# A change to a kernel

A Trainium2 kernel in raw Bass. Each change is traced through the code before it is run; then its result is given, and at the end why.

## The inputs

From the reference program:

~~~python
D_MODEL = 1024
BATCH = 1
SEQ = 1024
DEPTH = 2
GRID_W = 64
CTX_LEN = 256
N_MIXERS = 4
MIX_CONV, MIX_NAT, MIX_MLA, MIX_FNET = 0, 1, 2, 3
N_MOD = 6
FFN_HIDDEN = -(-8 * D_MODEL // (3 * 256)) * 256
NA_HEADS = 16
NA_HEAD_DIM = D_MODEL // NA_HEADS
NA_WIN_ROWS = 8
NA_WIN_COLS = 16
MLA_HEADS = 16
MLA_Q_RANK = D_MODEL // 4
MLA_KV_RANK = D_MODEL // 4
MLA_NOPE = 64
MLA_ROPE = 32
MLA_V = 64
FNET_GROUPS = 4
ROPE_BASE = 10000.0
NORM_EPS = 1e-6
Q_BLOCK = 128
kernel_name = "hybrid_interleaved_diffusion_trunk"
_drawn_inputs = setup_inputs
def setup_inputs(seed: int = 0) -> dict:
    key = jax.random.key(seed)
    ks = iter(jax.random.split(key, 32))
    D, F = D_MODEL, FFN_HIDDEN
    n_conv = len(range(MIX_CONV, DEPTH, N_MIXERS))
    n_nat = len(range(MIX_NAT, DEPTH, N_MIXERS))
    n_mla = len(range(MIX_MLA, DEPTH, N_MIXERS))
    n_fnet = len(range(MIX_FNET, DEPTH, N_MIXERS))
    def nrm(shape, scale):
        return jax.random.normal(next(ks), shape, jnp.float32) * scale
    def gain(shape):
        return 1.0 + nrm(shape, 0.05)
    return {
        "x": nrm((BATCH, SEQ, D), 1.0),
        "c": nrm((BATCH, D), 1.0),
        "ctx": nrm((BATCH, CTX_LEN, D), 1.0),
        "c_ctx": nrm((D,), 1.0),
        "mod_w": nrm((DEPTH, D, N_MOD * D), 0.5 * D ** -0.5),
        "mod_b": nrm((DEPTH, N_MOD * D), 0.02),
        "mix_norm_g": gain((DEPTH, D)),
        "ffn_norm_g": gain((DEPTH, D)),
        "conv_w_in": nrm((n_conv, D, 3 * D), D ** -0.5),
        "conv_w": nrm((n_conv, 3, D), 3 ** -0.5),
        "conv_w_out": nrm((n_conv, D, D), D ** -0.5),
        "nat_w_qkv": nrm((n_nat, D, 3 * D), D ** -0.5),
        "nat_rpb": nrm((n_nat, NA_HEADS, 2 * NA_WIN_ROWS - 1, 2 * NA_WIN_COLS - 1), 0.1),
        "nat_w_o": nrm((n_nat, D, D), D ** -0.5),
        "mla_w_dq": nrm((n_mla, D, MLA_Q_RANK), D ** -0.5),
        "mla_q_norm_g": gain((n_mla, MLA_Q_RANK)),
        "mla_w_uq": nrm((n_mla, MLA_Q_RANK, MLA_HEADS * (MLA_NOPE + MLA_ROPE)), MLA_Q_RANK ** -0.5),
        "mla_w_dkv": nrm((n_mla, D, MLA_KV_RANK + MLA_ROPE), D ** -0.5),
        "mla_kv_norm_g": gain((n_mla, MLA_KV_RANK)),
        "mla_w_ukv": nrm((n_mla, MLA_KV_RANK, MLA_HEADS * (MLA_NOPE + MLA_V)), MLA_KV_RANK ** -0.5),
        "mla_w_o": nrm((n_mla, MLA_HEADS * MLA_V, D), (MLA_HEADS * MLA_V) ** -0.5),
        "fnet_w_o": nrm((n_fnet, D, D), D ** -0.5),
        "ffn_w_in": nrm((DEPTH, D, 2 * F), D ** -0.5),
        "ffn_w_out": nrm((DEPTH, F, D), F ** -0.5),
        "final_norm_g": gain((D,)),
    }
def setup_inputs(seed=0):
    import zlib
    import numpy as np
    out = dict(_drawn_inputs(seed))
    spreads = {}
    factors = {'ffn_norm_g': 2.804, 'nat_rpb': 45.414, 'ctx': 38.704, 'c_ctx': 8.0}
    for name, (base, spread) in spreads.items():
        noise = np.random.default_rng([zlib.crc32(name.encode()), seed]).standard_normal(out[name].shape)
        drawn = base * np.exp(spread * noise) if base else spread * noise
        out[name] = __import__('jax').numpy.asarray(drawn.astype(out[name].dtype))
    for name, factor in factors.items():
        out[name] = (out[name] * factor).astype(out[name].dtype)
    return out
~~~

## The kernel

This version passes the check below. Parts that the changes do not touch are left out, as marked.

~~~python
from contextlib import ExitStack
import concourse.bass as bass
from concourse import mybir
F32 = mybir.dt.float32
F32R = mybir.dt.float32r
ALU = mybir.AluOpType
ACT = mybir.ActivationFunctionType
P = 128
BANK = 512
N_MOD = 6
GRID_W = 64
WIN_ROWS, WIN_COLS = 8, 16
EPS = 1e-6
MASKED = -1e30
SLOTS = 4
COL_TILE = 32
MOD_SETS = 3
V_STAGES = 4
MORE_SETS = 3
# ... lines 20 to 25 left out
def trunk(nc, x_t, ctx_t, c_t, mod_panels, mod_rest, mod_bias, norm_gains, conv_panels, conv_taps, ffn_panels,
          v_panels, qk_panels, wo_panels, rpb_padded, out_t):
    D = x_t.shape[0] * x_t.shape[1]
    KB = D // P
    TL, TC = x_t.shape[2], ctx_t.shape[2]
    T = TL + TC
# ... lines 32 to 34 left out
    PAIRS = D // P
# ... lines 36 to 40 left out
    MODS = N_MOD * KB
    ROWS = TL // GRID_W
    assert P == 2 * DH == 2 * GRID_W and ROWS == 2 * WIN_ROWS and CTX_TILES == 2 and KB == 8
    with ExitStack() as ctx:
        top = [(nc.sbuf_base + 63) // 64 * 64]
        def place(name, shape, dtype, at=None):
            size = 4
            for n in shape[1:]:
                size *= n
            size = (size + 31) // 32 * 32
            if at is None:
                at = top[0]
                top[0] += size
            return nc.alloc_sbuf_tensor_at(name, shape, dtype, offset=at), at + size
# ... lines 55 to 57 left out
        residual = keep("residual", [P, KB, T])
# ... lines 59 to 62 left out
        w_hi = keep("w_hi", [P, SLOTS, KB, P], F32R)
        w_lo = keep("w_lo", [P, SLOTS, KB, P], F32R)
# ... lines 65 to 72 left out
        mod_acc, _ = place("mod_acc", [P, 2, GROUP_COLS], F32, w_lo_at)
# ... lines 74 to 76 left out
        modulation = keep("modulation", [P, 2 * MODS, 2])
        mod_bias_sb = keep("mod_bias_sb", [P, 2 * MODS])
# ... lines 79 to 90 left out
        roots = keep("roots", [P, 2, BANK // P])
        spare = top[0]
        mod_raw, _ = place("mod_raw", [P, MOD_SETS, SLOTS, D], F32, act_at + 8 * KB * T)
        mod_rows, _ = place("mod_rows", [P, 2, BANK], F32, scratch_at)
        sum_rows = padded[:, 0:BANK]
        centred = prod[:, 0:2 * BANK].rearrange("p (b n) -> p b n", b=2)
        rstd = gate
        stage_v_hi, _ = place("stage_v_hi", [P, V_STAGES, 2 * P], F32, scratch_at)
        stage_v_lo, _ = place("stage_v_lo", [P, V_STAGES, 2 * P], F32, scratch_at + 4 * T)
        weight_at = act_at + 8 * KB * T
        raw_end, w_hi_end, w_lo_end = (weight_at + n * SLOTS * 4 * D for n in (1, 2, 3))
# ... lines 102 to 107 stand in the diff
        probs, nxt = place("probs", [P, 4, KEYS_IN + GRID_W], F32, residual_at)
        pt_hi, nxt = place("pt_hi", [P, 9, 2 * P], F32R, nxt)
        pt_lo, nxt = place("pt_lo", [P, 9, 2 * P], F32R, nxt)
        neg_s, nxt = place("neg_s", [P, 2, KEYS_IN], F32, nxt)
        assert nxt <= act_at, (nxt, act_at)
        q_st, nxt = place("q_st", [P, 2, TL], F32R, raw_end - SPARE_SLOTS)
        assert nxt <= raw_end, (nxt, raw_end)
        bias_full, nxt = place("bias_full", [P, 2, 16, GRID_W], F32, w_hi_end - SPARE_SLOTS)
        assert nxt <= w_hi_end, (nxt, w_hi_end)
        stage_hi, nxt = place("stage_hi", [P, BANK], F32, w_lo_end - SPARE_SLOTS)
        stage_lo, nxt = place("stage_lo", [P, BANK], F32, nxt)
        o_st_hi, nxt = place("o_st_hi", [P, 2 * P], F32, nxt)
        o_st_lo, nxt = place("o_st_lo", [P, 2 * P], F32, nxt)
        o_sum, nxt = place("o_sum", [P, 2 * P], F32, nxt)
        o_half, nxt = place("o_half", [P, 2 * P], F32, nxt)
        assert nxt <= w_lo_end, (nxt, w_lo_end)
        k_hi, nxt = place("k_hi", [P, 2, T], F32R, scratch_at)
        k_lo, nxt = place("k_lo", [P, 2, T], F32R, nxt)
        bias_inner, nxt = place("bias_inner", [P, 2, NB, GRID_W], F32, nxt)
        assert nxt <= scratch_end, (nxt, scratch_end)
        zeros, _ = place("zeros", [P, TC], F32, silu_at)
        squares, _ = place("squares", [P, SLOTS, BANK], F32, spare)
        wo_squares, _ = place("wo_squares", [P, 2 * SLOTS, BANK], F32, scratch_at)
        MORE_COLS = MORE_BLOCKS * P
        more_acc, nxt = place("more_acc", [P, 2, MORE_COLS], F32, spare)
        more_row, nxt = place("more_row", [P, MORE_SETS, MORE_COLS], F32, nxt)
        more_end = nxt
        v_at = spare
        v_st, spare = place("v_st", [P, 2, TOK_TILES, P], F32R, spare)
# ... lines 137 to 142 left out
        KQ = KB // 2
        PLAIN = 4
# ... lines 145 to 166 left out
        part, nxt = place("part", [P, 5, BANK], F32, scratch_at + 8 * T)
# ... lines 168 to 171 left out
        SEVEN_BANKS = (0, 1, 2, 3, 4, 5, 1)
        psum = ctx.enter_context(nc.psum_tensor("psum", [P, 8, BANK], F32))
# ... lines 174 to 179 left out
        def sem(name):
            return ctx.enter_context(nc.semaphore(name))
# ... lines 182 to 187 left out
        lo_done = [sem(f"lo_done{s}") for s in range(SLOTS)]
# ... lines 189 to 197 left out
        class NormSems:
            def __init__(self, n):
# ... lines 200 to 205 left out
                self.hi = sem(f"hi{n}")
# ... lines 207 to 217 left out
        class MixSems:
            def __init__(self, n, conv):
# ... lines 220 to 228 left out
                self.hi = sem(f"prod_hi{n}")
                self.lo = sem(f"prod_lo{n}")
# ... lines 231 to 235 left out
        EARLY = {"ffn0": 1, "ffn1": 2}
        block_hi, block_lo, block_sum = sem("block_hi"), sem("block_lo"), sem("block_sum")
        product_done, partial_act, partial_dve = sem("product_done"), sem("partial_act"), sem("partial_dve")
        term_sum, term_hi, term_lo = sem("term_sum"), sem("term_hi"), sem("term_lo")
        v_ready, v_hi_done, v_lo_done = sem("v_ready"), sem("v_hi_done"), sem("v_lo_done")
        v_out = [sem(f"v_out{n}") for n in range(V_STAGES)]
# ... lines 242 to 248 stand in the diff
        v_in = [sem("v_in0"), sem("v_in1")]
        bias_rows_in = [sem("bias_rows_in0"), sem("bias_rows_in1")]
        attn_consts = sem("attn_consts")
        bias_masked, bias_done = sem("bias_masked"), sem("bias_done")
        s_ready, band_done, s_done = sem("s_ready"), sem("band_done"), sem("s_done")
# ... lines 254 to 257 left out
        y_ready, y_added = sem("y_ready"), sem("y_added")
# ... lines 259 to 261 left out
        ALL, LAT = token_tiles(T), token_tiles(TL)
        REV = LAT[::-1]
        MOD_STEPS = MODS // 2 // SLOTS
        MORE_GROUPS = (MODS - MOD_STEPS * SLOTS) // MORE_BLOCKS
        assert MOD_STEPS == 2 * len(ALL) and MOD_STEPS * SLOTS + MORE_GROUPS * MORE_BLOCKS == MODS and MORE_GROUPS + 2 == KB
# ... lines 267 to 275 left out
        assert MOD_GROUPS + 2 < HIDDEN and MOD_GROUPS * GROUP_BLOCKS == MODS
        base = {}
        filled = [0] * SLOTS
        for phase, times in (("conv", (KB,) * 4), ("ffn0", (HIDDEN,) * 3 + (0,)), ("v", (2,) * 4),
                             ("qk", (PAIRS, PAIRS, 0, 0)), ("wo", (2,) * 4), ("ffn1", (HIDDEN,) * 3 + (0,))):
            base[phase] = list(filled)
# ... lines 282 to 291 left out
        GROUPS = [OUTER, INNER, INNER, OUTER]
# ... lines 293 to 295 left out
        def pt_target(tensor, group):
            slots = [g[0] for g in group]
            if 5 in slots or 6 in slots:
                flat = tensor[:].rearrange("p s q -> p (s q)")
                start = slots[0] * 2 * P + (P if slots[0] == 6 else 0)
                return flat[:, start:start + 3 * P], 3 * P
            return tensor[:, slots[0]:slots[1] + 1:slots[1] - slots[0], :], 4 * P
        QK_TILES = [(0, *tile) for tile in LAT] + [(1, *tile) for tile in ALL]
# ... lines 304 to 310 stand in the diff
            assert sum(counts) == QK_MATMULS
# ... lines 312 to 317 stand in the diff
        V_ORDER = V_FIRST + [(1, t) for t in range(4, TOK_TILES)] + [(q, t) for q in (2, 3) for t in range(TOK_TILES)]
        V_SOON = V_ORDER.index((0, TOK_TILES - 1))
        V_BEHIND = {(1, 1): (0,), (1, 2): (1,), (1, 3): (2,), (1, 4): (3,), (1, 5): (4,), (1, 6): (5,), (1, 7): (6,),
                    (2, 0): (7,)}
        V_SPLITS = {3: 2, 6: 3}
        def kind_of(t0):
# ... lines 324 to 330 left out
        G_LO, G_HI, U_LO, U_HI = (raw[:, n // 2, (n % 2) * BANK:(n % 2 + 1) * BANK] for n in range(4))
# ... lines 332 to 338 left out
        def _(sp):
# ... lines 340 to 349 left out
            sp.dma_start(residual[:, :, 0:TL], x_t.rearrange("k p t -> p k t")).then_inc(x_in, 16)
            sp.dma_start(residual[:, :, TL:T], ctx_t.rearrange("k p t -> p k t")).then_inc(x_in, 16)
# ... lines 352 to 390 left out
            def load_rest(g, pair):
                at_least(sp, rest_acc, MORE_STEPS + GROUP_STEPS * g + 4 * (pair - 1))
                sp.dma_start(mod_in[pair % 2][:], mod_rest[g, 2 * pair:2 * pair + 2].rearrange("k p c -> p k c")
                             ).then_inc(mod_rows_in[pair % 2], 16)
            load_ffn0(0)
            load_ffn0(1)
            sp.wait_ge(hi_done[3], base["v"][3])
            sp.wait_ge(lo_done[3], base["v"][3])
# ... lines 399 to 418 left out
            for kb in range(KB):
                sp.dma_start(residual_dram[kb], residual[:, kb, 0:TL]).then_inc(residual_out, 16)
# ... lines 421 to 438 left out
            def store_qk(i, n):
                s, t0, tn = QK_TILES[n]
                sp.wait_ge(qk_lo_done, NQK * i + n + 1)
                for dram, stage in zip((q_dram, k_dram)[s], (stage_hi, stage_lo)):
                    sp.dma_start(dram[i, :, t0:t0 + tn], stage[:, 0:tn]).then_inc(qk_out, 16)
# ... lines 444 to 447 left out
            def load_heads(i, b):
                sp.wait_ge(qk_out, 32 * NQK * (i + 1))
                at_least(sp, s_ready, 16 * i + 8 * b - 8)
                for part in range(2):
                    sp.dma_start(q_st[part * DH:(part + 1) * DH, b].bitcast(F32),
                                 q_dram[part][i, b * DH:(b + 1) * DH, :]).then_inc(qk_in[b], 16)
                for part, dst in enumerate((k_hi, k_lo)):
                    for half in range(2):
                        sp.dma_start(dst[half * DH:(half + 1) * DH, b].bitcast(F32),
                                     k_dram[part][i, b * DH:(b + 1) * DH, :]).then_inc(qk_in[b], 16)
            def load_v(i, b):
                at_least(sp, pv_ready, 8 * i + 4 * b - 4)
                for part in range(2):
                    tiles = slice(part * TOK_TILES // 2, (part + 1) * TOK_TILES // 2)
                    sp.dma_start(v_st[:, b, tiles].bitcast(F32),
                                 v_dram[2 * i + b, :, tiles].rearrange("p t n d -> p t (n d)")).then_inc(v_in[b], 16)
            def store_o(i, u):
                h0, q0 = DH * (u // 4), 4 * (u % 4) * GRID_W
                sp.wait_ge(o_lo_done, UNITS * i + u + 1)
                for dram, stage in zip(o_dram, (o_st_hi, o_st_lo)):
                    sp.dma_start(dram[i, h0:h0 + DH, q0:q0 + 2 * P], stage[h0:h0 + DH, :]).then_inc(o_out, 16)
# ... lines 469 to 475 stand in the diff
            sp.wait_ge(v_ready, 4 * TOK_TILES)
            load_bias(0, 0)
            load_bias(0, 1)
            for n in range(NQK):
                store_qk(0, n)
            for n in range(V_STAGES):
                sp.wait_ge(v_out[n], 32 * len(V_ORDER) // V_STAGES)
            sp.wait_ge(hi_done[2], base["qk"][2])
            sp.wait_ge(hi_done[3], base["qk"][3])
            sp.wait_ge(lo_done[2], base["qk"][2])
            sp.wait_ge(lo_done[3], base["qk"][3])
# ... lines 487 to 491 left out
            def attention(i, panels=True, heads=True, queries=True):
                first = isinstance(i, int) and i == 0
                if panels:
                    load_qk_panel(i + 2, 0)
                    load_qk_panel(i + 2, 1)
                elif heads:
# ... lines 498 to 524 stand in the diff
                    load_bias(i + 1, 1)
                store_o(i, 4)
                if queries:
                    store_qk(i + 2, 0)
                if heads:
                    load_heads(i + 1, 1)
                if heads and not panels:
                    sp.wait_ge(qk_ready, NQK * PAIRS)
                    load_o(0)
                store_o(i, 5)
                if heads and not panels:
                    load_o(1)
                if not heads:
                    sp.wait_ge(s_ready, 2 * UNITS * PAIRS)
                    for s in (2, 3):
                        load_panel("wo", s, 0, wo_panels[s])
                store_o(i, 6)
                if heads and not panels:
                    load_o(2)
# ... lines 544 to 549 left out
            attention(PAIRS - 1, panels=False, heads=False, queries=False)
            def load_residual(kb):
                sp.dma_start(residual[:, kb, 0:TL], residual_dram[kb]).then_inc(residual_in[kb // 2], 16)
            sp.wait_ge(pv_ready, UNITS * PAIRS)
            load_residual(0)
            load_residual(1)
# ... lines 556 to 562 stand in the diff
                load_panel("wo", p % 4, p // 4, wo_panels[p])
            for j in range(PLAIN + 1):
                for s in range(3):
                    load_panel("ffn1", s, j, ffn_panels[1, j, s])
            with sp.Fori(PLAIN + 1, HIDDEN) as j:
                for s in range(2):
# ... lines 569 to 571 left out
            for b, (t0, tn) in enumerate(REV):
                for kb in range(KB):
                    sp.wait_ge(final_done, b * KB + kb + 1)
                    sp.dma_start(out_t[kb, :, t0:t0 + tn], residual[:, kb, t0:t0 + tn]).then_inc(final_out, 16)
            sp.wait_ge(final_out, 16 * KB * len(LAT))
        def square_of(n, b, kb, tn):
            first = (kb // SLOTS) * tn if n in (1, 2) and b == 2 else 0
            return squares[:, kb % SLOTS, first:first + tn]
        @block.tensor
        def _(pe):
            def mod_rows_of(i):
                at_least(pe, mod_copied, i - 1)
                pe.wait_ge(mod_raw_in[i % MOD_SETS], 16 * SLOTS * (i // MOD_SETS + 1))
                for kb in range(KB):
                    at = COL_TILE * (kb % SLOTS)
                    mm = pe.matmul(psum[at:at + COL_TILE, i % 2, :], silu_c[:, kb, :],
                                   mod_raw[:, i % MOD_SETS, :, kb * P:(kb + 1) * P],
                                   start=(kb < SLOTS), stop=(kb >= SLOTS))
                mm.then_inc(mod_raw_used, 1)
            def mod_turn(i):
                pe.wait_ge(mod_copied, i + 1)
                at_least(pe, mod_ready, i - 1)
                for s in range(SLOTS):
                    mm = pe.matmul(psum[:, 6 + i % 2, 2 * s:2 * s + 2], mod_rows[:, i % 2, s * P:(s + 1) * P],
                                   fold[:], start=True, stop=True)
                mm.then_inc(mod_turned, 1)
            def norm_half(n, tiles, b, half):
                tn = tiles[b][1]
                pe.wait_ge(norms[n].squared, b * KB + (half + 1) * SLOTS)
                for t in range(SLOTS):
                    at = COL_TILE * t
                    mm = pe.matmul(psum[at:at + COL_TILE, 3 + b, 0:tn], ones[:, 0:COL_TILE],
                                   square_of(n, b, half * SLOTS + t, tn), start=(half == 0), stop=(half == 1))
                mm.then_inc(norms[n].summed, 1)
            def norm_fold(n, tiles, b):
# ... lines 607 to 612 left out
                for t in range(tn // P):
                    mm = pe.matmul(psum[:, 3 + b, t:t + 1], sum_rows[:, t * P:(t + 1) * P], ones[:, 0:1],
                                   start=True, stop=True)
                mm.then_inc(norms[n].summed, 1)
# ... lines 617 to 640 left out
            def project_by_tile(phase, s, i, bank, tiles, ready, extra):
                pe.wait_ge(lo_done[s], base[phase][s] + i + 1)
                for b, (t0, tn) in enumerate(tiles):
                    for kb in range(KB):
                        for n, (w, h) in enumerate(((w_hi, act_hi), (w_hi, act_lo), (w_lo, act_hi))):
                            mm = pe.matmul(psum[:, bank + b, 0:tn], w[:, s, kb, :], h[:, kb, t0:t0 + tn],
                                           start=(kb == 0 and n == 0), stop=(kb == KB - 1 and n == 2))
                        if kb == KB - 1:
                            mm.then_inc(ready, 1)
# ... lines 650 to 652 left out
            def project(phase, s, i, bank, tiles, ready, extra=lambda kb: None, acts=(act_hi, act_lo), early=None):
                if early is None:
                    pe.wait_ge(lo_done[s], base[phase][s] + i + 1)
                for kb in range(KB):
                    if early is not None and kb == 0:
                        pe.wait_ge(early_lo, early)
                    elif early is not None and kb == KQ:
                        pe.wait_ge(lo_done[s], base[phase][s] + i + 1)
                    for n, (w, h) in enumerate(((w_hi, 0), (w_hi, 1), (w_lo, 0))):
                        for b, (t0, tn) in enumerate(tiles):
                            mm = pe.matmul(psum[:, bank + b, 0:tn], w[:, s, kb, :], acts[h][:, kb, t0:t0 + tn],
                                           start=(kb == 0 and n == 0), stop=(kb == KB - 1 and n == 2))
                            if kb == KB - 1 and n == 2:
                                mm.then_inc(ready, 1)
                    extra(kb)
# ... lines 668 to 674 left out
            def project_behind_norm(n, phase, slots, banks, tiles, readies):
                for b, (t0, tn) in enumerate(tiles):
                    for kb in range(KB):
                        wait_lows(pe, norms[n], b * KB + kb)
                        for s, bank, ready in zip(slots, banks, readies):
                            if b == kb == 0:
                                pe.wait_ge(lo_done[s], base[phase][s] + 1)
                            for part, (w, h) in enumerate(((w_hi, act_hi), (w_hi, act_lo), (w_lo, act_hi))):
                                mm = pe.matmul(psum[:, bank + b, 0:tn], w[:, s, kb, :], h[:, kb, t0:t0 + tn],
# ... lines 684 to 688 left out
            def out_piece(m, s, ob, r, j, count, t0, tn, bank=None):
                if bank is None:
                    pe.wait_ge(m.added, j * count + r + 1)
                for n, (w, h) in enumerate(((w_hi, prod_hi), (w_hi, prod_lo), (w_lo, prod_hi))):
                    mm = pe.matmul(psum[:, 6 + r % 2 if bank is None else bank, 0:tn], w[:, s, ob, :], h[:, t0:t0 + tn],
                                   start=(n == 0), stop=(n == 2))
                mm.then_inc(m.out, 1)
            def out_pieces(m, phase, s, j, tiles, pieces):
                for r in pieces:
# ... lines 698 to 701 left out
                    ob, b = divmod(r, len(tiles))
# ... lines 703 to 726 left out
            def column_sums(acc, blocks, done):
                pe.wait_ge(rest_acc, done)
                for c in range(2):
                    for block in range(blocks):
                        at = BANK // 2 + c * blocks + block
                        mm = pe.matmul(psum[:, 5, at:at + 1], acc[:, c, block * P:(block + 1) * P],
# ... lines 733 to 740 left out
            def conv_step(j, summed=None):
                def between(projection):
                    def extra(kb):
# ... lines 744 to 750 left out
                        for r in conv_spread[projection * KB + kb]:
                            ob, b = divmod(r, len(ALL))
# ... lines 753 to 780 left out
            def ffn_step(m, phase, n, tiles, j, summed=None, last=False):
# ... lines 782 to 792 left out
                project(phase, 0, j, 0, tiles, m.a, between,
                        early=EARLY[phase] if isinstance(j, int) and j == 1 else None)
# ... lines 795 to 808 left out
            def v_products(n, kb):
# ... lines 810 to 813 left out
                for part, (h, w) in enumerate(((act_hi, w_hi), (act_lo, w_hi), (act_hi, w_lo))):
                    mm = pe.matmul(psum[:, V_BANKS[n % len(V_BANKS)], 0:2 * P], h[:, kb, t * P:(t + 1) * P],
                                   w[:, panels, kb, :], start=(kb == 0 and part == 0),
                                   stop=(kb == KB - 1 and part == 2))
                if kb == KB - 1:
                    mm.then_inc(v_ready, 1)
            def v_tile(n):
                quarter, t = V_ORDER[n]
                if V_ORDER.index((quarter, 0)) == n:
                    for s in (2 * (quarter % 2), 2 * (quarter % 2) + 1):
                        pe.wait_ge(lo_done[s], base["v"][s] + quarter // 2 + 1)
                for kb in range(KB):
                    v_products(n, kb)
            for s in (0, 1):
                pe.wait_ge(lo_done[s], base["v"][s] + 1)
# ... lines 829 to 847 left out
            def qk_matmuls(i, tile, bank, lo, hi):
                s, t0, tn = QK_TILES[tile]
                if lo == 0:
                    pe.wait_ge(lo_done[s], base["qk"][s] + i + 1)
                for r in range(lo, hi):
                    kb, part = divmod(r, 3)
                    w, h = ((w_hi, act_hi), (w_hi, act_lo), (w_lo, act_hi))[part]
                    mm = pe.matmul(psum[:, bank, 0:tn], w[:, s, kb, :], h[:, kb, t0:t0 + tn],
                                   start=(r == 0), stop=(r == QK_MATMULS - 1))
                if hi == QK_MATMULS:
                    mm.then_inc(qk_ready, 1)
            for n, bank in enumerate(FIRST_BANKS):
                if bank in FIRST_BANKS[:n]:
                    pe.wait_ge(qk_lo_done, n - FIRST_BANKS[:n][::-1].index(bank))
                qk_matmuls(n // NQK, n % NQK, bank, 0, QK_MATMULS)
            def scores(i, u, ab):
# ... lines 864 to 871 left out
                for bank, col, key, n in ((0, 0, TL, TC), (0, TC, k0, TC), (1, 0, k0 + TC, rest)):
                    for part, k in enumerate((k_hi, k_lo)):
                        mm = pe.matmul(psum[:, 2 * ab + bank, col:col + n], q_st[:, b, q0:q0 + P],
                                       k[:, b, key:key + n], start=(part == 0), stop=(part == 1))
                mm.then_inc(s_ready, 1)
            def turn(i, u, g):
# ... lines 878 to 882 left out
                for slot, _, starts in GROUPS[u % 4][g]:
                    for ab, start in enumerate(starts):
                        if start is not None:
                            mm = pe.transpose(psum[:, 4 + (group0[u] + g) % 2, col:col + P],
                                              probs[:, 2 * (u % 2) + ab, start:start + P], ident[:])
                            col += P
                mm.then_inc(pt_ready, 1)
            def values(i, u, g):
# ... lines 891 to 896 left out
                tile0 = ROW0[u % 4][0] * GRID_W // P
                for m, (slot, key, _) in enumerate(groups[g]):
                    tile = {"c0": TL // P, "c1": TL // P + 1}.get(key, tile0 + key if isinstance(key, int) else 0)
                    for part, pt in enumerate((pt_hi, pt_lo)):
                        mm = pe.matmul(psum[:, value_bank(i, u), 0:2 * P], v_st[:, u // 4, tile, :], pt[:, slot, :],
                                       start=(g == 0 and m == 0 and part == 0),
# ... lines 903 to 909 stand in the diff
                if lo == 0:
                    pe.wait_ge(qk_lo_done, NQK * (i + ahead) + tile)
                qk_matmuls(i + ahead, tile, QK_BANK, lo, hi)
            def attention(i, reach):
                last = reach == 0
                for u in range(UNITS):
                    n = len(GROUPS[u % 4])
                    for g in range(n):
# ... lines 918 to 922 left out
                        fill(i, group0[u] + g, reach)
# ... lines 924 to 930 left out
            pe.wait_ge(qk_lo_done, NQK)
# ... lines 932 to 934 left out
            pe.wait_ge(qk_lo_done, len(FIRST_BANKS))
# ... lines 936 to 943 left out
            attention(PAIRS - 1, 0)
            def wo_half(half):
                for b, (t0, tn) in enumerate(LAT):
                    pe.wait_ge(norms[3].squared, len(LAT) * SLOTS * (half + 1))
                    for t in range(SLOTS):
                        at = COL_TILE * t
# ... lines 950 to 963 stand in the diff
            for b in range(len(LAT)):
                norm_fold(3, LAT, b)
            for b in range(len(LAT)):
                norm_rows(3, LAT, b)
            ffn_step(ffns[1], "ffn1", 3, LAT, 0)
            for j in range(1, PLAIN):
                ffn_step(ffns[1], "ffn1", 3, LAT, j)
            def seventh(j, n, where, moving, pieces=None):
                pe.wait_ge(block_lo, 7 * (j - PLAIN) + n + 1)
                for q in range(KQ):
                    for w, b in ((w_hi, 0), (w_hi, 1), (w_lo, 0)):
                        first = q == 0 and w is w_hi and b == 0
                        last = q == KQ - 1 and w is w_lo
                        mm = pe.matmul(psum[:, SEVEN_BANKS[n], :], w[:, where // 2, (where % 2) * KQ + q, :], moving[b][q],
                                       start=first, stop=last)
                        if last:
                            mm.then_inc(product_done, 1)
                    if pieces is not None:
                        out_pieces(ffns[1], "ffn1", 2, j - 1, LAT if isinstance(j, int) and j == PLAIN else REV,
                                   pieces[q:q + 1])
            def seven_step(j):
                m, first = j - PLAIN, isinstance(j, int) and j == PLAIN
                if first:
# ... lines 987 to 990 left out
                if first:
# ... lines 992 to 1012 left out
        def _(act):
# ... lines 1014 to 1016 left out
            def split_hi(phase, s, i, waits=()):
# ... lines 1018 to 1021 left out
                act.activation(panel(w_hi, s), raw[:, s], ACT.Copy).then_inc(hi_done[s], 1)
# ... lines 1023 to 1035 left out
            def norm_copy(n, tiles, b):
                tn = tiles[b][1]
                act.wait_ge(norms[n].summed, SUMS * b + 2 if n == 0 else 2 + b if n == 3 else HALF1[b])
                act.activation(sum_rows[:, 0:tn], psum[:, 3 + b, 0:tn], ACT.Copy).then_inc(sums_copied, 1)
# ... lines 1040 to 1045 left out
            def norm_rows(n, tiles, b):
                t0, tn = tiles[b]
                act.wait_ge(norms[n].summed, 3 + len(LAT) + b if n == 3 else ROWS[b])
                act.activation(rstd[:, t0:t0 + tn], psum[:, 3 + b, 0:tn], ACT.Copy).then_inc(sums_rooted, 1)
            def norm(n, tiles, ready=None, behind=None):
# ... lines 1051 to 1056 left out
                def high(b, kb):
# ... lines 1058 to 1061 left out
                    act.activation(act_hi[:, kb, t0:t0 + tn], centred[:, q % 2, 0:tn], ACT.Identity,
                                   bias=by).then_inc(m.hi, 1)
# ... lines 1064 to 1111 left out
            def conv_step(j, last=False):
# ... lines 1113 to 1119 left out
                for b, (t0, tn) in enumerate(ALL):
                    act.wait_ge(conv.c, n * j + b + 1)
                    act.wait_ge(conv.b_used, n * j + b + 1)
                    act.activation(gate[:, t0:t0 + tn], psum[:, b, 0:tn], ACT.Copy).then_inc(conv.c_copied, 1)
# ... lines 1124 to 1132 left out
            def ffn_step(m, phase, tiles, j, last=False):
                n = len(tiles)
                first = isinstance(j, int) and j == 0
                at_least(act, m.prod, n * j)
                for b, (t0, tn) in enumerate(tiles):
                    act.wait_ge(m.a, n * j + b + 1)
                    if first and b == n - 1:
                        act.wait_ge(raw_in[0], (base[phase][0] + 2) * 16)
                        act.activation(panel(w_hi, 0)[:, 0:D // 2], raw[:, 0, 0:D // 2], ACT.Copy).then_inc(early_hi, 1)
                    act.activation(gate[:, t0:t0 + tn], psum[:, b, 0:tn], ACT.Silu).then_inc(m.a_copied, 1)
                if first:
                    act.activation(panel(w_hi, 0)[:, D // 2:D], raw[:, 0, D // 2:D], ACT.Copy).then_inc(hi_done[0], 1)
# ... lines 1145 to 1159 left out
            def v_high(n):
                act.wait_ge(v_ready, n + 1)
                at_least(act, v_out[n % V_STAGES], 32 * (n // V_STAGES))
                act.activation(stage_v_hi[:, n % V_STAGES].bitcast(F32R), psum[:, V_BANKS[n % len(V_BANKS)], 0:2 * P],
                               ACT.Copy).then_inc(v_hi_done, 1)
# ... lines 1165 to 1181 left out
            def qk_high(i, n, bank=QK_BANK):
                s, _, tn = QK_TILES[n]
                act.wait_ge(qk_ready, NQK * i + n + 1)
# ... lines 1185 to 1200 left out
            def pt_high(i, u, g):
                act.wait_ge(pt_ready, PAIR_GROUPS * i + group0[u] + g + 1)
                dst, n = pt_target(pt_hi, GROUPS[u % 4][g])
# ... lines 1204 to 1206 left out
                act.activation(dst, src, ACT.Copy).then_inc(pt_hi_done, 1)
            def half(i, u):
                act.wait_ge(pv_ready, UNITS * i + u + 1)
                at_least(act, sum_done, UNITS * i + u)
                act.activation(o_half[0:DH, :], psum[DH:P, value_bank(i, u), 0:2 * P], ACT.Copy).then_inc(half_done, 1)
            def out_high(i, u):
# ... lines 1213 to 1215 left out
                act.activation(o_st_hi[h0:h0 + DH, :].bitcast(F32R), o_sum[h0:h0 + DH, :],
                               ACT.Copy).then_inc(o_hi_done, 1)
            def attention(i, reach):
                first = isinstance(i, int) and i == 0
                last = reach == 0
                def drain(group):
# ... lines 1222 to 1227 stand in the diff
                    if more:
                        exponentials(nxt_i, nxt_u, 0)
                    pt_high(i, u, 0)
                    drain(group0[u])
                    if more:
                        exponentials(nxt_i, nxt_u, 1)
                    pt_high(i, u, 1)
                    drain(group0[u] + 1)
                    if not (first and u == 0):
# ... lines 1237 to 1239 left out
                    if not (first and u == 0):
# ... lines 1241 to 1244 left out
                    if u in (2, 5) and not last:
                        phase, n = ("qk", i + 2) if reach == 2 else ("wo", 0)
# ... lines 1247 to 1277 left out
            def term_high(q):
                act.wait_ge(term_sum, 8 * (q + 1))
                for term in (term2, term3, term1):
                    act.activation(term[0][q], term[2][q], ACT.Copy).then_inc(term_hi, 1)
            def term4_high(q):
                act.wait_ge(term_sum, 8 * KQ + 3 * (q + 1))
                act.activation(term4[0][q], term4[2][q], ACT.Copy).then_inc(term_hi, 1)
            def block_high(where, source):
                act.activation(quad(w_hi, where), source, ACT.Copy).then_inc(block_hi, 1)
            def sum_high(where, source):
                act.activation(w_hi[:, where // 2, (where % 2) * KQ:(where % 2 + 1) * KQ, :].rearrange(
                    "p (a c) b -> p a (c b)", a=2), source, ACT.Copy).then_inc(block_hi, 1)
            def panels_in(s, j):
                act.wait_ge(raw_in[s], (base["ffn1"][s] + j + 1) * 16)
# ... lines 1292 to 1319 left out
            def product_high_of(j, b, slot):
                m, (t0, tn) = ffns[1], LAT[b]
                act.wait_ge(m.prod, len(LAT) * j + (1 if b == 1 else 2))
                act.activation(prod_hi[:, t0:t0 + tn], part[:, slot, :], ACT.Copy).then_inc(m.hi, 1)
            def seven_step(j, last=False):
                m, n, first = j - PLAIN, len(LAT), isinstance(j, int) and j == PLAIN
# ... lines 1326 to 1369 left out
        def _(dve):
# ... lines 1371 to 1400 left out
            for t in range(1, SLOTS):
                first = ident[:, 0:2] if t == 1 else fold[:]
# ... lines 1403 to 1413 left out
            def norm_scales(*which):
                for n in which:
                    first = (n // 2) * MODS + (n % 2) * 3 * KB
# ... lines 1417 to 1518 left out
            def conv_step(j, summed=None, group=None):
                n, gates = len(ALL), 2 * KB
                some = not (isinstance(j, int) and j == 0)
                if some:
                    for r in range(4 * n):
                        ob, b = divmod(r, n)
# ... lines 1525 to 1547 left out
                if some:
                    for r in range(4 * n, KB * n):
                        ob, b = divmod(r, n)
# ... lines 1551 to 1565 left out
            def rest_block(g, kb):
                if kb % 2 == 0:
                    pair = kb // 2
# ... lines 1569 to 1625 left out
            def qk_low(i, n, bank=QK_BANK):
                s, _, tn = QK_TILES[n]
                dve.wait_ge(qk_hi_done, NQK * i + n + 1)
                dve.scalar_tensor_tensor(out=stage_lo[:, 0:tn].bitcast(F32R), in0=psum[:, bank, 0:tn],
                                         scalar=(SCALE, 1.0)[s], in1=stage_hi[:, 0:tn], op0=ALU.mult,
                                         op1=ALU.subtract).then_inc(qk_lo_done, 1)
# ... lines 1632 to 1640 left out
            def bias_scores(i, u, ab):
# ... lines 1642 to 1661 left out
                dve.tensor_tensor_reduce(neg_s[:, ab, 0:TC], both[:, 0:TC], zeros[:], -1.0, stats[:, pb, 0:1],
                                         ALU.add, ALU.min, stats[:, pb, 1:2]).then_inc(s_done, 1)
# ... lines 1664 to 1667 left out
            def pt_low(i, u, g):
                dst, n = pt_target(pt_lo, GROUPS[u % 4][g])
                hi, _ = pt_target(pt_hi, GROUPS[u % 4][g])
# ... lines 1671 to 1674 left out
                dve.tensor_tensor(dst, src, hi, ALU.subtract).then_inc(pt_lo_done, 1)
            def head_sum(i, u):
# ... lines 1677 to 1681 left out
                dve.tensor_tensor(o_sum[h0:h0 + DH, :], psum[0:DH, value_bank(i, u), 0:2 * P], o_half[0:DH, :],
                                  ALU.add).then_inc(sum_done, 1)
            def attention(i, reach):
                first = isinstance(i, int) and i == 0
                last = reach == 0
                def drain(group):
# ... lines 1688 to 1690 left out
                for u in range(UNITS):
# ... lines 1692 to 1701 left out
                    if not (first and u == 0):
# ... lines 1703 to 1719 left out
            with dve.Fori(1, PAIRS - 2) as i:
                attention(i, 2)
            attention(PAIRS - 2, 1)
            attention(PAIRS - 1, 0)
            head_sum(PAIRS - 1, UNITS - 1)
# ... lines 1725 to 1730 stand in the diff
                                             in1=residual[:, p, t0:t0 + tn], op0=ALU.mult,
                                             op1=ALU.add).then_inc(y_added, 1)
            norm(3, LAT)
            gates = MODS + 5 * KB
            ffn_step(ffns[1], LAT, 0, gates)
            def subtract(out, a, b, op, done):
                at_least(dve, term_sum, done - 1)
                dve.tensor_tensor(out, a, b, op).then_inc(term_sum, 1)
            def term_step(done):
                q = done // 8
                t1, t2, t3 = (term[2][q] for term in (term1, term2, term3))
                steps = ((t1, b12[0][q], b11[0][q], ALU.subtract), (t1, t1, b12[1][q], ALU.add),
                         (t1, t1, b11[1][q], ALU.subtract), (t3, b22[0][q], b12[0][q], ALU.subtract),
                         (t3, t3, b22[1][q], ALU.add), (t3, t3, b12[1][q], ALU.subtract),
                         (t2, b22[0][q], t1, ALU.subtract), (t2, t2, b22[1][q], ALU.add))
                subtract(*steps[done % 8], done + 1)
            def term4_step(done):
# ... lines 1748 to 1751 left out
                steps = ((t4, b21[0][q], term2[0][q], ALU.subtract), (t4, t4, term2[1][q], ALU.subtract),
                         (t4, t4, b21[1][q], ALU.add))
                subtract(*steps[done % 3], 8 * KQ + done + 1)
            def plain_step(j):
                m, n = ffns[1], len(LAT)
                for ob in range(KB):
                    add_block(m, ob, j - 1, LAT, gates)
                    done = sum(sum(ops) for ops in TERM_OPS[:j - 1]) + sum(TERM_OPS[j - 1][:ob])
                    for n_op in range(done, done + TERM_OPS[j - 1][ob]):
                        term_step(n_op)
                dve.wait_ge(m.hi, n * j)
                dve.wait_ge(m.lo, n * j)
                for b, (t0, tn) in enumerate(LAT):
                    dve.wait_ge(m.a_copied, n * j + b + 1)
                    dve.wait_ge(m.b, n * j + b + 1)
                    dve.tensor_tensor(prod[:, t0:t0 + tn], psum[:, 3 + b, 0:tn], gate[:, t0:t0 + tn],
                                      ALU.mult).then_inc(m.prod, 1)
# ... lines 1769 to 1771 left out
            def combine(out, n, other):
                dve.tensor_tensor(part[:, out, :], psum[:, SEVEN_BANKS[n], :], part[:, other, :],
                                  ALU.add).then_inc(partial_dve, 1)
            def product_low_of(j, b, slot, count):
                m, (t0, tn) = ffns[1], LAT[b]
                dve.wait_ge(m.hi, len(LAT) * j + count)
                dve.tensor_tensor(prod_lo[:, t0:t0 + tn], part[:, slot, :], prod_hi[:, t0:t0 + tn],
                                  ALU.subtract).then_inc(m.lo, 1)
            def seven_step(j):
                m, n, first = j - PLAIN, len(LAT), isinstance(j, int) and j == PLAIN
                def adds(lo, hi):
                    for r in range(lo, hi):
                        ob, b = divmod(r, n)
# ... lines 1785 to 1787 left out
                if first:
                    dve.wait_ge(ffns[1].lo, n * PLAIN)
# ... lines 1790 to 1811 left out
                dve.tensor_tensor(part[:, U2, :], part[:, U2, :], part[:, P1, :], ALU.mult).then_inc(ffns[1].prod, 1)
# ... lines 1813 to 1815 left out
                dve.tensor_tensor(part[:, U3, :], part[:, U3, :], part[:, G0, :], ALU.mult).then_inc(ffns[1].prod, 1)
# ... lines 1817 to 1822 left out
            for b, (t0, tn) in enumerate(REV):
                dve.wait_ge(norms[4].summed, ROWS[b])
                for kb in range(KB):
                    dve.scalar_tensor_tensor(out=residual[:, kb, t0:t0 + tn], in0=residual[:, kb, t0:t0 + tn],
                                             scalar=gains[:, 4, kb:kb + 1], in1=psum[:, 3 + b, 0:tn],
                                             op0=ALU.mult, op1=ALU.mult).then_inc(final_done, 1)
# ... lines 1829 to 1831 left out
        def _(pool):
# ... lines 1833 to 1839 left out
            reach = WIN_COLS // 2
            for half in range(2):
# ... lines 1842 to 1847 left out
                pool.affine_select(out=right, in_=right, compare_op=ALU.is_ge, fill=MASKED,
                                   base=reach - 1 - WIN_COLS, pattern=[[-1, GRID_W - WIN_COLS]],
# ... lines 1850 to 1866 left out
            def ffn_step(phase, j, last=False):
                if isinstance(j, int) and j == 0:
                    first, second = slice(0, D // 2), slice(D // 2, D)
# ... lines 1870 to 1917 left out
            def attention(i, reach):
                first = isinstance(i, int) and i == 0
# ... lines 1920 to 1960 left out
            def sum_low(where, source, done):
                pool.wait_ge(block_hi, done)
                hi, lo = (t[:, where // 2, (where % 2) * KQ:(where % 2 + 1) * KQ, :].rearrange(
# ... lines 1964 to 1993 left out
            def seven_step(j, last=False):
                m, first = j - PLAIN, isinstance(j, int) and j == PLAIN
# ... lines 1996 to 2013 left out
def kernel(x, c, ctx, c_ctx, mod_w, mod_b, mix_norm_g, ffn_norm_g, conv_w_in, conv_w, conv_w_out, nat_w_qkv,
# ... lines 2015 to 2023 left out
    D = arr["x"].shape[-1]
    KB = D // P
    TL, TC = arr["x"].shape[1], arr["ctx"].shape[1]
# ... lines 2027 to 2064 left out
~~~

## The check

Each version is built for the chip and then run in the instruction-level simulator with its race detector on. The run must end, and the outputs must be finite and agree with the reference within bounds. A version can fail by a data race, a semaphore race, a deadlock, NaN or inf, wrong values, a read of memory that it has not written, or a refusal by the build. The simulator fills memory that was never written with NaN and refuses most reads of bytes that still belong to an earlier tile. The race detector takes semaphore waits and drains, with what follows from them, as order. Queue order serves between TensorE's matmuls and transposes, except in the row-tile case below; on another engine it does not order a compute instruction's write after an earlier compute instruction's read, whatever the distance. It also counts as data races, when nothing orders them, two engines on one PSUM bank and 32-partition quadrant, reads included; two matmuls from different row tiles of one tiling mode into one bank and quadrant; and two Pool instructions in which different Q7 cores both read or both write the same 16 partitions, the cores being counted from each operand's start partition. A wait on an engine's compute instruction covers its earlier compute instructions. Most reads of SBUF or PSUM bytes last written under another tensor's name are refused, padding included.

## Change 1, to the kernel above

~~~diff
--- before.py
+++ after.py
@@ -102,6 +102,8 @@
         SPARE_SLOTS = 2 * 4 * D
         o_hi, nxt = place("o_hi", [P, PAIRS, TL], F32R, act_at)
         o_lo, nxt = place("o_lo", [P, PAIRS, TL], F32R, nxt)
+        assert nxt <= weight_at, (nxt, weight_at)
+        wo_partial, nxt = place("wo_partial", [P, 3, BANK], F32, nxt)
         assert nxt <= weight_at, (nxt, weight_at)
         NB = WIN_ROWS + 1
         KEYS_IN, KEYS_OUT = TC + NB * GRID_W, TC + WIN_ROWS * GRID_W
@@ -242,7 +244,8 @@
         qk_ready, qk_hi_done, qk_lo_done = sem("qk_ready"), sem("qk_hi_done"), sem("qk_lo_done")
         qk_out = sem("qk_out")
         o_out = sem("o_out")
-        o_most_in, o_last_in = sem("o_most_in"), sem("o_last_in")
+        o_in = [sem(f"o_in{n}") for n in range(4)]
+        wo_part, wo_kept, wo_folded = sem("wo_part"), sem("wo_kept"), sem("wo_folded")
         residual_out = sem("residual_out")
         residual_in = [sem(f"residual_in{n}") for n in range(KB // 2)]
         qk_in = [sem("qk_in0"), sem("qk_in1")]
@@ -304,7 +307,7 @@
         NQK, K_FIRST = len(QK_TILES), len(LAT)
         QK_BANK, PV_BANK = 7, 6
         def value_bank(i, u):
-            return PV_BANK + u % 2 if isinstance(i, int) and i == PAIRS - 1 else PV_BANK
+            return PV_BANK
         QK_MATMULS = 3 * KB
         FIRST_BANKS = (2, 3, 4, 5, 2, 4, 5)
         def chunks(ahead, tile, group, counts):
@@ -312,6 +315,13 @@
             return {group + n: (ahead, tile, sum(counts[:n]), sum(counts[:n + 1])) for n in range(len(counts))}
         QK_CHUNKS = {**chunks(1, 2, 0, (5, 5, 5, 5, 4)), **chunks(1, 3, 6, (6, 6, 6, 6)), **chunks(1, 4, 11, (8, 8, 8)),
                      **chunks(2, 0, 15, (5, 5, 5, 5, 4)), **chunks(2, 1, 21, (5, 5, 5, 5, 4))}
+        WO_EARLY = ((1, 0), (1, 1), (0, 1))
+        O_GROUP = (0, 0, 0, 1, 1, 1, 2, 3)
+        O_FIRST = {0: 96, 3: 96, 6: 32, 7: 32}
+        WO_MATMULS = 3 * (PAIRS - 1)
+        WO_CHUNKS = {first + n: (item, 4 * n, WO_MATMULS if n == 4 else 4 * n + 4)
+                     for item, first in enumerate((6, 13, 20)) for n in range(5)}
+        WO_DRAINED = {12: 0, 19: 1, 26: 2}
         QK_DRAINED = {6: (1, 2), 11: (1, 3), 15: (1, 4), 21: (2, 0), 27: (2, 1)}
         V_BANKS = (2, 0, 1, 6, 7)
         V_FIRST = [(0, t) for t in range(4)] + [(1, t) for t in range(4)] + [(0, t) for t in range(4, TOK_TILES)]
@@ -469,7 +479,7 @@
             def load_o(pair):
                 sp.wait_ge(o_out, 32 * UNITS * (pair + 1))
                 for dst, dram in zip((o_hi, o_lo), o_dram):
-                    sp.dma_start(dst[:, pair].bitcast(F32), dram[pair]).then_inc(o_most_in, 16)
+                    sp.dma_start(dst[:, pair].bitcast(F32), dram[pair]).then_inc(o_in[O_GROUP[pair]], 16)
             load_qk_panel(1, 0)
             load_qk_panel(1, 1)
             sp.wait_ge(bias_in, 32 * HEADS)
@@ -498,27 +508,24 @@
                     for s in range(2):
                         load_panel("wo", s, 0, wo_panels[s])
                 load_v(i, 1)
+                if not heads:
+                    for pair in (3, 4, 5):
+                        load_o(pair)
                 if not first:
                     store_o(i - 1, UNITS - 1)
                 store_o(i, 0)
                 if not heads:
-                    load_o(3)
+                    load_o(6)
                 if heads:
                     load_bias(i + 1, 0)
                     store_qk(i + 1, 2)
                 store_o(i, 1)
-                if not heads:
-                    load_o(4)
                 if heads:
                     store_qk(i + 1, 3)
                 store_o(i, 2)
-                if not heads:
-                    load_o(5)
                 if heads:
                     store_qk(i + 1, 4)
                 store_o(i, 3)
-                if not heads:
-                    load_o(6)
                 if heads:
                     load_heads(i + 1, 0)
                     load_v(i + 1, 0)
@@ -556,7 +563,7 @@
             store_o(PAIRS - 1, UNITS - 1)
             sp.wait_ge(o_out, 32 * UNITS * PAIRS)
             for dst, dram in zip((o_hi, o_lo), o_dram):
-                sp.dma_start(dst[:, PAIRS - 1].bitcast(F32), dram[PAIRS - 1]).then_inc(o_last_in, 16)
+                sp.dma_start(dst[:, PAIRS - 1].bitcast(F32), dram[PAIRS - 1]).then_inc(o_in[O_GROUP[PAIRS - 1]], 16)
             for kb in range(2, KB):
                 load_residual(kb)
             for p in range(4, PAIRS):
@@ -903,7 +910,29 @@
                                        stop=(g == len(groups) - 1 and m == 1 and part == 1))
                 if g == len(groups) - 1:
                     mm.then_inc(pv_ready, 1)
+            def wo_matmuls(item, lo, hi):
+                ob, b = WO_EARLY[item]
+                t0, tn = LAT[b]
+                if lo == 0:
+                    pe.wait_ge(lo_done[ob], base["wo"][ob] + 1)
+                    if item == 0:
+                        pe.wait_ge(qk_lo_done, NQK * PAIRS)
+                    else:
+                        pe.wait_ge(wo_kept, item)
+                for r in range(lo, hi):
+                    kb, part = divmod(r, 3)
+                    if part == 0 and item == 0 and kb in O_FIRST:
+                        pe.wait_ge(o_in[O_GROUP[kb]], O_FIRST[kb])
+                    w, h = ((w_hi, o_hi), (w_hi, o_lo), (w_lo, o_hi))[part]
+                    mm = pe.matmul(psum[:, QK_BANK, 0:tn], w[:, ob, kb, :], h[:, kb, t0:t0 + tn],
+                                   start=(r == 0), stop=(r == WO_MATMULS - 1))
+                if hi == WO_MATMULS:
+                    mm.then_inc(wo_part, 1)
             def fill(i, group, reach):
+                if reach == 0:
+                    if group in WO_CHUNKS:
+                        wo_matmuls(*WO_CHUNKS[group])
+                    return
                 ahead, tile, lo, hi = QK_CHUNKS.get(group, (reach + 1, 0, 0, 0))
                 if ahead > reach:
                     return
@@ -950,14 +979,27 @@
                         mm = pe.matmul(psum[at:at + COL_TILE, 3 + b, 0:tn], ones[:, 0:COL_TILE],
                                        wo_squares[:, len(LAT) * t + b, 0:tn], start=(half == 0), stop=(half == 1))
                 mm.then_inc(norms[3].summed, 1)
-            def last_pair(kb):
-                if kb == PAIRS - 2:
-                    pe.wait_ge(o_last_in, 32)
-            pe.wait_ge(o_most_in, 32 * (PAIRS - 1))
+            def wo_project(p):
+                s = p % 4
+                pe.wait_ge(lo_done[s], base["wo"][s] + p // 4 + 1)
+                for kb in range(KB):
+                    if kb == PAIRS - 1:
+                        pe.wait_ge(o_in[O_GROUP[kb]], O_FIRST[kb])
+                    for n, (w, h) in enumerate(((w_hi, o_hi), (w_hi, o_lo), (w_lo, o_hi))):
+                        for b, (t0, tn) in enumerate(LAT):
+                            early = (p, b) in WO_EARLY
+                            if early and kb < PAIRS - 1:
+                                continue
+                            mm = pe.matmul(psum[:, 6 * (p % 2) + b, 0:tn], w[:, s, kb, :], h[:, kb, t0:t0 + tn],
+                                           start=(n == 0 and kb == (PAIRS - 1 if early else 0)),
+                                           stop=(kb == KB - 1 and n == 2))
+                            if kb == KB - 1 and n == 2:
+                                mm.then_inc(y_ready, 1)
+            pe.wait_ge(wo_kept, len(WO_EARLY))
             pe.wait_ge(sum_done, UNITS * PAIRS)
             for p in range(PAIRS):
                 at_least(pe, y_added, len(LAT) * (p - 1))
-                project("wo", p % 4, p // 4, 6 * (p % 2), LAT, y_ready, last_pair, acts=(o_hi, o_lo))
+                wo_project(p)
                 if p == SLOTS:
                     wo_half(0)
             wo_half(1)
@@ -1222,6 +1264,10 @@
                     ahead, tile = QK_DRAINED.get(group, (reach + 1, 0))
                     if ahead <= reach:
                         qk_high(i + ahead, tile)
+                    if last and group in WO_DRAINED:
+                        item = WO_DRAINED[group]
+                        act.wait_ge(wo_part, item + 1)
+                        act.activation(wo_partial[:, item, :], psum[:, QK_BANK, :], ACT.Copy).then_inc(wo_kept, 1)
                 for u in range(UNITS):
                     nxt_i, nxt_u = (i, u + 1) if u < UNITS - 1 else (i + 1, 0)
                     more = not (last and u == UNITS - 1)
@@ -1725,6 +1771,14 @@
             for p in range(PAIRS):
                 dve.wait_ge(residual_in[p // 2], 32)
                 for b, (t0, tn) in enumerate(LAT):
+                    if (p, b) in WO_EARLY:
+                        item = WO_EARLY.index((p, b))
+                        dve.wait_ge(wo_kept, item + 1)
+                        dve.scalar_tensor_tensor(out=residual[:, p, t0:t0 + tn], in0=wo_partial[:, item, 0:tn],
+                                                 scalar=modulation[:, MODS + 2 * KB + p, 0:1],
+                                                 in1=residual[:, p, t0:t0 + tn], op0=ALU.mult,
+                                                 op1=ALU.add).then_inc(wo_folded, 1)
+                        dve.wait_ge(wo_folded, 3 if p == 1 and b == 1 else p + b)
                     dve.wait_ge(y_ready, len(LAT) * p + b + 1)
                     dve.scalar_tensor_tensor(out=residual[:, p, t0:t0 + tn], in0=psum[:, 6 * (p % 2) + b, 0:tn],
                                              scalar=modulation[:, MODS + 2 * KB + p, 0:1],
~~~

### Trace

1. The hunks in order.
   - Placement: `wo_partial` [P,3,512] F32 after `o_lo`.
   - Semaphores: `o_in[0..3]` replace `o_most_in`/`o_last_in`; `wo_part`, `wo_kept`, `wo_folded` are new.
   - `value_bank` always returns bank 6.
   - Tables `WO_EARLY`, `O_GROUP`, `O_FIRST`, `WO_CHUNKS`, `WO_DRAINED` are added.
   - SP: `load_o` increments group semaphores; pairs 3 to 6 load earlier; the last pair uses `o_in[3]`.
   - PE: `wo_matmuls` in bank 7, called from `fill` at reach 0; `wo_project` replaces `project("wo", ...)`.
   - ACT: the drain copies bank 7 into `wo_partial`.
   - DVE: the partial is folded into `residual` ahead of the ordinary y addition.

2. Space. `weight_at` is `act_at + 8 * KB * T` = 8·8·1280 = 81920 bytes past `act_at`. `o_hi` and `o_lo` take 2·8·1024·4 = 65536. `wo_partial` adds 3·512·4 = 6144, ending at 71680. The assert holds. The bytes lie in the old activation region, so the question is whether QK matmuls still read them. Item 0 waits `qk_lo_done` at `NQK * PAIRS`, which follows the last QK matmul, and ACT writes only after `wo_part`. Closed. `wo_partial` is written under its own name before DVE reads it, all 512 columns.

3. Group semaphores. Pairs 0 to 2 add 3·2·16 = 96 to `o_in[0]`; pairs 3 to 5 add 96 to `o_in[1]`; pair 6 adds 32 to `o_in[2]`; pair 7 adds 32 to `o_in[3]`. `O_FIRST` gives 96, 96, 32, 32 at kb 0, 3, 6, 7. Every wait needs the complete total, so no partial mix satisfies one.

4. Could the early loads deadlock SP? `load_o(5)` in `attention(7)` needs `o_out` ≥ 32·8·6 = 1536, all from stores issued by `attention(6)`. `load_o(6)` needs 1792, whose last store is `store_o(6, 7)`, issued just before along with `store_o(7, 0)`. Could the increments of `store_o(7, 0)` help to meet that 1792? That depends on whether the refill of the staging pair `o_st_hi`/`o_st_lo` follows the earlier store; the wait inside `out_high` is left out. The former code also placed `load_o(6)` after stores of pair 7, so this exposure is not new. Earlier QK reads of the bytes are covered by `sp.wait_ge(qk_ready, NQK * PAIRS)` ahead of `load_o(0)`.

5. Chunks. `WO_MATMULS` is 21. Item 0 runs in groups 6 to 10 as (0,4), (4,8), (8,12), (12,16), (16,21); item 1 in 13 to 17; item 2 in 20 to 24. Drains come at 12, 19 and 26, after each item. kb 6 starts at r = 18 in group 10 and needs pair 6, loaded after `store_o(7, 0)`. From the drain tables a pair has 28 groups over eight units, so group 10 is well after unit 0. No cycle appears. Items 1 and 2 wait `wo_kept` at 1 and 2 before reusing bank 7, which orders PE against the ACT read. Panels for slots 0 and 1 are waited with `lo_done`.

6. Bank 6. With `value_bank` fixed, unit u of the last pair reuses bank 6, as every earlier pair does. The waits in `values` are left out; `half` and `head_sum` call the same function. Bank 7 is thereby free for the partial items.

7. `wo_project`. p = 0 uses banks 0 and 1, p = 1 banks 6 and 7. Before the loop PE waits `wo_kept` ≥ 3 and `sum_done` ≥ `UNITS * PAIRS`, so banks 6 and 7 have been read. For early items kb 0 to 6 are skipped, and kb 7, n 0 starts the group; p = 0, b = 0 runs all kb. `y_ready` rises once per tile in b order, so `len(LAT) * p + b + 1` matches.

8. DVE fold, by hand. The loop visits (0,0), (0,1), (1,0), (1,1). The wait is `dve.wait_ge(wo_folded, 3 if p == 1 and b == 1 else p + b)`.
   - (0,1): item 2; the fold raises `wo_folded` to 1; the wait is 0+1 = 1. Correct.
   - (1,0): item 0; the fold will raise it to 2; the wait is 1+0 = 1, already met by (0,1).
   - (1,1): item 1; the fold raises it to 3; the wait is 3. Correct.

9. Does another line order the two instructions at (1,0)? The fold writes `residual[:, 1, t0:t0 + tn]` for tile 0, and the next instruction reads those bytes as `in1` and writes them again. Between them remain the `wo_folded` wait at 1 and `dve.wait_ge(y_ready, 3)`. `y_ready` 3 comes from PE's p = 1 projection, which is gated by `at_least(pe, y_added, 0)`, `o_in` and `lo_done`, and by nothing that follows this fold. `y_added` rises only on the second instruction. No drain is printed. The Trainium skill's VectorE page states that the pipeline flush does not make a same-engine read-after-write safe. The pair is therefore unordered, on every schedule, since the value 1 has been reached before (1,0).

10. Is it rather a semaphore race? All `wo_folded` increments come from one engine in order, and the wait at 1 is met by the first of them; what is missing is an order on the data. Operands otherwise are legal: SBUF inputs to VectorE, a PSUM read by ScalarE, F32R operands as before.

11. Weighing: the loads, the chunks, bank 7 and `wo_partial` close on printed lines, apart from the omitted waits noted. The (1,0) fold does not: its wait asks 1 where 2 is needed, leaving a read and a write of `residual` unordered after a write. The forecast is a data race reported by the detector.

Verdict before the run: it fails with a data race (chance of passing: 4 in 100).

### Result

The version failed with a data race.

~~~text
RaceCondition: Single-core race (core 0)
READ(residual_49) without proper synchronization with prior op WRITE(residual_49) which is DVE instruction #2570, but this READ is only synchronized with DVE instructions through #2568.
Prior Instruction I-13791 : DVE TensorScalarPtr wait:S[wo_kept]>=1 out=[dt.float32@residual_49_set+1280:[[10240, 128], [1, 512]]] in=[dt.float32@wo_partial_83_set:[[1536, 128], [1, 512]], dt.float32@modulation_63_set+130:[[192, 128], [1, 1]], dt.float32@residual_49_set+1280:[[10240, 128], [1, 512]]] op0=AluOpType.mult reverse0=False op1=AluOpType.add reverse1=False apply_transpose=False is_tensor_scalar_addr=False is_scalar_tensor_tensor=True is_tensor_tensor_scan=False negate_second_output=False  update:S[wo_folded]++1
Current Instruction I-13794 : DVE TensorScalarPtr wait:S[y_ready]>=3 out=[dt.float32@residual_49_set+1280:[[10240, 128], [1, 512]]] in=[dt.float32@psum_set+3072:[[4096, 128], [1, 512]], dt.float32@modulation_63_set+130:[[192, 128], [1, 1]], dt.float32@residual_49_set+1280:[[10240, 128], [1, 512]]] op0=AluOpType.mult reverse0=False op1=AluOpType.add reverse1=False apply_transpose=False is_tensor_scalar_addr=False is_scalar_tensor_tensor=True is_tensor_tensor_scan=False negate_second_output=False  update:S[y_added]++1
~~~

## Trying a fix

Steps 8 and 9 found it: DVE #2570, I-13791, is the (1,0) fold; I-13794, with `y_ready` 3, is the ordinary addition. The wait at 1 reaches only #2568, the (0,1) fold. A repair of this wait must ask 2 there, keeping 1 and 3 elsewhere.

~~~diff
--- before.py
+++ after.py
@@ -1779,5 +1779,5 @@
                                                  in1=residual[:, p, t0:t0 + tn], op0=ALU.mult,
                                                  op1=ALU.add).then_inc(wo_folded, 1)
-                        dve.wait_ge(wo_folded, 3 if p == 1 and b == 1 else p + b)
+                        dve.wait_ge(wo_folded, len(LAT) * p + b)
                     dve.wait_ge(y_ready, len(LAT) * p + b + 1)
                     dve.scalar_tensor_tensor(out=residual[:, p, t0:t0 + tn], in0=psum[:, 6 * (p % 2) + b, 0:tn],
~~~

With two tiles in `LAT`, the wait becomes 1, 2 and 3 at (0,1), (1,0) and (1,1), exactly the count each fold brings, so each addition follows its fold. No value exceeds the folds already issued, so no deadlock arises. No space or bank changes. What remains is a fault hidden behind the first, such as an omitted wait in `values` or the order of later writes over `wo_partial`; the printed lines make that unlikely. Chance of passing: 91 in 100.

The patched version passed the check.

The run confirms, in the simulator only since the patched version was not run on a chip, that the (1,0) addition is now ordered after its fold. The patch cures the fault: it raises one wait from 1 to 2, leaves the waits at (0,1) and (1,1) as they were, and gives up no part of the change. The printed code shows no other place to mend. The doubt about `values` rested on left-out lines, and the check found no fault there.

## Why change 1 failed

The Trainium skill's VectorE page states that the pipeline flush does not make a same-engine read-after-write safe. The check accepts a semaphore wait or a drain as that order, and neither stands between the two instructions that reaches the fold. Before the change this loop held one addition per `residual` tile, so no such pair arose.

That page measured stale tail columns on trn2, so a chip can be harmed too. It measured other instructions; this pair was not run there, and a late `y_ready` could hide the fault.

The trace in hindsight. The forecast was right. Steps 8 and 9 decided it, and they hold: the count at (1,0) and the search for another line that orders the pair.

Step 4 has a slip that does not bear on the result. It says that 1536 comes "all from stores issued by `attention(6)`". Of the stores it counts, only `store_o(5, 7)` is issued there; the others come from `attention(5)` and earlier calls.

Step 4 also rested on the left-out wait in `out_high`, and step 6 on the left-out waits in `values`. The patched version keeps the early loads, the `o_in` groups, the bank 7 chunks and `wo_partial` while changing only the wait value, and it passed, so those doubts are settled for the simulator.

To carry over. When a VectorE instruction reads bytes that an earlier VectorE instruction wrote, and a semaphore wait is to order the two, list the semaphore's value after each increment in loop order and check that the wait cannot be met before the writer's completion is counted.
